# A change to a kernel

A Trainium2 kernel in raw Bass. Each change is traced through the code before it is run; then its result is given, and at the end why.

## The inputs

From the reference program:

~~~python
D_MODEL = 1024
BATCH = 1
SEQ = 256
DEPTH = 1
MOBA_HEADS = 8
MOBA_HEAD_DIM = 64
MOBA_WIDTH = MOBA_HEADS * MOBA_HEAD_DIM
MOBA_BLOCK = 256
MOBA_TOPK = 3
MOBA_QCHUNK = 16
HGRN_HEADS = 4
HGRN_EXPAND = 128
HGRN_HEAD_DIM = 128
HGRN_WIDTH = HGRN_HEADS * HGRN_EXPAND
HGRN_CHUNK = 64
IN_SIZES = (MOBA_WIDTH, MOBA_WIDTH, MOBA_WIDTH,
            HGRN_WIDTH, HGRN_WIDTH, HGRN_WIDTH, HGRN_WIDTH,
            D_MODEL, D_MODEL)
IN_COLS = sum(IN_SIZES)
PEER_HEADS = 8
PEER_NKEYS = 128
PEER_EXPERTS = PEER_NKEYS * PEER_NKEYS
PEER_KEY_DIM = 128
PEER_HALF = PEER_KEY_DIM // 2
PEER_TOPK = 16
PEER_TOKEN_CHUNK = 512
DEEPNORM_ALPHA = (2.0 * DEPTH) ** 0.25
DEEPNORM_BETA = (8.0 * DEPTH) ** -0.25
LN_EPS = 1e-5
RMS_EPS = 1e-6
kernel_name = "hybrid_moba_hgrn2_peer_deepnorm_adaln"
F32 = jnp.float32
_drawn_inputs = setup_inputs
def setup_inputs(seed: int = 0) -> dict:
    key = jax.random.key(seed)
    ks = jax.random.split(key, 20)
    D, L = D_MODEL, DEPTH
    n = jax.random.normal
    return {
        'x': n(ks[0], (BATCH, SEQ, D), F32),
        'c': n(ks[1], (BATCH, D), F32),
        'w_ada': n(ks[2], (L, D, 6 * D), F32) * (0.5 * D ** -0.5),
        'b_ada': n(ks[3], (L, 6 * D), F32) * 0.01,
        'w_in': n(ks[4], (L, D, IN_COLS), F32) * D ** -0.5,
        'w_branch_a': n(ks[5], (L, MOBA_WIDTH, D), F32) * (MOBA_WIDTH ** -0.5 * DEEPNORM_BETA),
        'w_branch_b': n(ks[6], (L, HGRN_WIDTH, D), F32) * (HGRN_WIDTH ** -0.5 * DEEPNORM_BETA),
        'w_out': n(ks[7], (L, D, D), F32) * (D ** -0.5 * DEEPNORM_BETA),
        'hgrn_lb': 1.0 + 0.1 * n(ks[8], (L + 1, HGRN_WIDTH), F32),
        'hgrn_norm_g': 1.0 + 0.01 * n(ks[9], (L, HGRN_WIDTH), F32),
        'ln1_g': 1.0 + 0.01 * n(ks[10], (L, D), F32),
        'ln1_b': 0.01 * n(ks[11], (L, D), F32),
        'peer_wq': n(ks[12], (L, D, PEER_HEADS * PEER_KEY_DIM), F32) * D ** -0.5,
        'peer_subkeys': n(ks[13], (L, PEER_HEADS, 2, PEER_NKEYS, PEER_HALF), F32) * PEER_HALF ** -0.5,
        'peer_u': n(ks[14], (L, PEER_EXPERTS, D), F32) * D ** -0.5,
        'peer_v': n(ks[15], (L, PEER_EXPERTS, D), F32) * DEEPNORM_BETA,
        'ln2_g': 1.0 + 0.01 * n(ks[16], (L, D), F32),
        'ln2_b': 0.01 * n(ks[17], (L, D), F32),
    }
def setup_inputs(seed=0):
    import zlib
    import numpy as np
    out = dict(_drawn_inputs(seed))
    spreads = {}
    factors = {'b_ada': 5.304,
     'hgrn_lb': 23.841,
     'hgrn_norm_g': 200.0,
     'ln1_g': 66.909,
     'ln1_b': 66.349,
     'ln2_g': 194.414,
     'ln2_b': 188.271,
     'w_branch_a': 2.78}
    for name, (base, spread) in spreads.items():
        noise = np.random.default_rng([zlib.crc32(name.encode()), seed]).standard_normal(out[name].shape)
        drawn = base * np.exp(spread * noise) if base else spread * noise
        out[name] = __import__('jax').numpy.asarray(drawn.astype(out[name].dtype))
    for name, factor in factors.items():
        out[name] = (out[name] * factor).astype(out[name].dtype)
    return out
~~~

## The kernel

This version passes the check below. Parts that the changes do not touch are left out, as marked.

~~~python
from contextlib import ExitStack
import concourse.bass as bass
from concourse import mybir
P = 128
F32 = mybir.dt.float32
F32R = mybir.dt.float32r
U32 = mybir.dt.uint32
I32 = mybir.dt.int32
ALU = mybir.AluOpType
ACT = mybir.ActivationFunctionType
AX = mybir.AxisListType.X
T = 256
TT = T // P
D = 1024
KC = D // P
# ... lines 16 to 20 left out
NK = 128
PH = 8
TOPK = 16
# ... lines 24 to 32 left out
NG = NK // 2
RING = 4
FIRST = 6
FW = 256 * FIRST
# ... lines 37 to 43 stand in the diff
POOL_PIECES = 22
EXP_AFTER = (8, 16, 28, 38)
NORMAL_AT = 79
INDEX_AFTER = 40
# ... lines 48 to 56 stand in the diff
    return sum(1 for p in OH_AT if p // 2 <= g)
# ... lines 58 to 64 stand in the diff
    return m + 1 if m < ADDED else m
def used(b, h=1):
    return 2 * (b - FIRST) + h + 1
def evac_count(b):
    mine = b in DVE_EVAC
    return sum(1 for x in range(b + 1) if (x in DVE_EVAC) == mine)
def ada_at(b):
# ... lines 72 to 78 left out
    assert first >= ADA_TILES
    return out
def layer(nc, xT_d, x_d, c_d, ada1_d, ada3_d, w_ada_d, b_cols_d, b_ada_d, w1_d, ws_d, lb_d, norm_g_d, ln1_g_d, ln1_b_d, ln1_cols_d,
          keys_d, u_d, v_d, u_rows_d, ln2_g_d, ln2_b_d, x1_d, gates_d, out_d):
    with ExitStack() as ctx:
        base = nc.sbuf_base + (-nc.sbuf_base) % 64
        def sb(name, at, shape, dt=F32):
            return nc.alloc_sbuf_tensor_at(name, [P] + list(shape), dt, offset=base + 4 * at)
        def sem(name):
            return ctx.enter_context(nc.semaphore(name))
        raw = sb("raw", 0, [RING, 1024])
        w_hi = sb("w_hi", 4096, [RING, 1024], F32R)
        w_lo = sb("w_lo", 8192, [RING, 1024], F32R)
        a_hi = sb("a_hi", 12288, [KC, T], F32R)
        a_lo = sb("a_lo", 14336, [KC, T], F32R)
        SM, AR = 16384, 17344
        small_at = [SM]
        def small(name, n, dt=F32):
            at = small_at[0]
            small_at[0] += -(-n // 8) * 8
            assert small_at[0] <= AR
            return sb(name, at, [n], dt)
        ident = small("ident", P)
        iota = small("iota", P)
        c_col = small("c_col", KC)
        c_sig = small("c_sig", KC)
        sc_col = small("sc_col", KC)
        ones_col = small("ones_col", 1)
        ones_pp = small("ones_pp", P)
        token = small("token", 1)
        lb_raw = small("lb_raw", 2 * HG)
        lb_max = small("lb_max", HG)
        lb_e = small("lb_e", 2 * HG)
        lb_col = small("lb_col", HG)
        om_lb = small("om_lb", HG)
        mod1 = small("mod1", 2 * KC)
        b_cols = small("b_cols", 2 * KC)
        mod2 = small("mod2", 2 * KC)
        mod2_sum = small("mod2_sum", 2 * KC)
        decay = small("decay", HG * NCH)
        rmax = small("rmax", 2 * TT)
        rsum = small("rsum", 2 * TT)
        rinv = small("rinv", 2 * TT)
        sumsq = small("sumsq", TT * HG)
        rms = small("rms", TT * HG)
        rms_i = small("rms_i", TT * HG)
        ln_cols = small("ln_cols", 4 * KC)
        sb_cols = small("sb_cols", KC)
        warm = small("warm", 1)
        bn = small("bn", TT * 4 * 6)
        mv = small("mv", TT * 2)
        std = small("std", TT)
        rstd = small("rstd", TT)
        shift1 = small("shift1", 1)
# ... lines 133 to 139 stand in the diff
        raw1 = [sb(f"raw1_{s}", AR + 11264 + FW * s, [FW]) for s in range(CHUNK_SLOTS)]
        hi1 = [sb(f"hi1_{s}", AR + 3072 + FW * s, [FW], F32R) for s in range(2)]
        lo1 = [sb(f"lo1_{s}", AR + (6144, 32768)[s], [FW], F32R) for s in range(2)]
        ada1 = [sb(f"ada1_{s}", AR + (0, 8192, 19456)[s], [2, D]) for s in range(CHUNK_SLOTS)]
# ... lines 144 to 168 left out
        sc_row = sb("sc_row", AR + 26624, [D])
        x_nat = sb("x_nat", AR + 12800, [TT, D])
# ... lines 171 to 177 left out
        gt1 = sb("gt1", AR + 10240, [D])
# ... lines 179 to 181 left out
        x1 = sb("x1", AR + 8192, [TT, D])
        h2f = sb("h2f", AR + 20480, [KC, T])
        qpT = sb("qpT", AR + 20480, [PH, T])
        keys = sb("keys", AR + 27648, [PH, 2 * NK])
        R0 = AR + 32768
        s_cut = sb("s_cut", R0 + 256, [2, NK])
        cand = sb("cand", R0 + 512, [TOPK, TOPK])
        c_cut = sb("c_cut", R0 + 768, [TOPK * TOPK])
        top_i = sb("top_i", R0 + 1024, [4, 2, TOPK], U32)
        pos = sb("pos", R0 + 1152, [4, TOPK], U32)
        posf = sb("posf", R0 + 1216, [8, TOPK])
        top_v = sb("top_v", R0 + 1536, [2, TOPK])
# ... lines 194 to 220 stand in the diff
        ln2_b = sb("ln2_b", E0 + 4096, [D])
        z2 = sb("z2", E0 + 5120, [TT, D])
# ... lines 223 to 233 stand in the diff
            bank = pv[0] if t == 1 and k in (2, 3) else px[2 * t + k // 4]
            return bank[:, (k % 4) * P:(k % 4 + 1) * P]
        def acc_bank(b):
            return p1[b] if b < FIRST else pw[b % 2]
        iota_p = pv[0][:, 0:P]
        top_b = pv[0][:, P:P + TOPK]
        top_f = pv[0][:, P + TOPK:P + 9 * TOPK].rearrange("p (x k) -> p x k", k=TOPK)
        pos2 = pv[0][:, P + 9 * TOPK:P + 17 * TOPK].bitcast(U32)
        raw_landed = [sem(f"raw_landed{s}") for s in range(RING)]
# ... lines 243 to 290 left out
        score_done, score_used = sem("score_done"), sem("score_used")
        best_ready, gate_exp, gate_ready = sem("best_ready"), sem("gate_exp"), sem("gate_ready")
        zero_ready, zero_landed = sem("zero_ready"), sem("zero_landed")
# ... lines 294 to 302 stand in the diff
        wsplit_hi, wsplit_lo = sem("wsplit_hi"), sem("wsplit_lo")
        end_landed, y_done = sem("end_landed"), sem("y_done")
        x1_back = sem("x1_back")
# ... lines 306 to 308 left out
        block = ctx.enter_context(nc.Block())
# ... lines 310 to 317 left out
        def _(sp):
            def load_piece(m):
                if m - RING == ADDED:
                    sp.wait_ge(hi_ready, ADDED + 1)
                elif m >= RING:
                    sp.wait_ge(lo_ready, lo_count(m - RING))
                sp.dma_start(raw[:, m % RING], piece_src(m)).then_inc(raw_landed[m % RING], 16)
# ... lines 325 to 363 left out
            for b in range(FIRST + 2, NA):
# ... lines 365 to 374 left out
                if b == WQ:
                    sp.wait_ge(keys_cleared, 1)
                    for half in range(2):
                        q = slice(half * DH, (half + 1) * DH)
                        sp.dma_start(keys[q, :, half * NK:(half + 1) * NK], keys_d[q]).then_inc(keys_landed, 16)
            def load_gates(n):
                if n >= 2:
                    sp.wait_ge(w_gated, G_ROWS * (n - 1))
# ... lines 383 to 385 left out
            for m in range(UP, VP + NK):
                if m == UP + 2 * INDEX_AFTER + 6:
                    sp.wait_ge(sp_named, 1)
                    sp.wait_ge(gate_ready, 2 * TT)
                    for k in range(QUADS):
                        q = slice(k * NS, (k + 1) * NS)
                        sp.dma_start(sp_idx[q, :], sp_place[T1:P, q]).then_inc(sp_landed, 16)
                        sp.dma_start(sp_gate[q, :], gate[1][T1:P, :, :].rearrange("p h k -> p (h k)")[:, q]).then_inc(sp_landed, 16)
                if m == VP:
                    sp.wait_ge(scattered, 16 * PH * TOPK)
                    sp.wait_ge(oh_used, OH)
# ... lines 397 to 402 left out
                if GT2_LOAD <= r < GT2_LOAD + 4 * KC and (r - GT2_LOAD) % 4 == 0:
                    k = (r - GT2_LOAD) // 4
                    if k == 0:
                        sp.wait_ge(piece_used, VP + GT2_ROW)
                    if k >= 2:
                        sp.wait_ge(gt2_summed, k - 1)
                    sp.dma_start(ada2[k % 2][:, :], w_ada_d[k * P:(k + 1) * P, 3 * D:4 * D]).then_inc(ada2_landed[k % 2], 16)
# ... lines 410 to 419 left out
        def _(pool):
            n = [0]
            def link(ins):
                n[0] += 1
                ins.then_inc(pool_chain, 1)
                pool.wait_ge(pool_chain, n[0])
            def split_lo(m):
                pool.wait_ge(hi_ready, m + 1)
                nc.gpsimd.tensor_tensor(w_lo[:, m % RING], raw[:, m % RING], w_hi[:, m % RING].bitcast(F32), ALU.subtract) \
# ... lines 429 to 432 left out
            link(nc.gpsimd.memset(ident[:, :], 0.0))
            nc.gpsimd.affine_select(out=ident[:, :], in_=ident[:, :], compare_op=ALU.not_equal, fill=1.0,
                                    base=0, pattern=[[-1, P]], channel_multiplier=1).then_inc(consts, 1)
            link(nc.gpsimd.iota(dist[:, 0:P].bitcast(I32), pattern=[[-1, P]], base=0, channel_multiplier=1))
            link(nc.gpsimd.iota(dist[:, P:3 * P].bitcast(I32), pattern=[[-1, 2 * P]], base=P, channel_multiplier=1))
            link(nc.gpsimd.tensor_copy(dist[:, :], dist[:, :].bitcast(I32)))
            link(nc.gpsimd.affine_select(out=dist[:, 0:P], in_=dist[:, 0:P], compare_op=ALU.is_ge, fill=FAR,
                                         base=0, pattern=[[-1, P]], channel_multiplier=1))
            nc.gpsimd.affine_select(out=dist[:, P:3 * P], in_=dist[:, P:3 * P], compare_op=ALU.is_ge, fill=FAR,
                                    base=P, pattern=[[-1, 2 * P]], channel_multiplier=1).then_inc(consts, 1)
            link(nc.gpsimd.iota(token[:, :].bitcast(I32), pattern=[[0, 1]], base=0, channel_multiplier=1))
            nc.gpsimd.tensor_copy(token[:, :], token[:, :].bitcast(I32))
            link(nc.gpsimd.iota(iota[:, :].bitcast(I32), pattern=[[1, P]], base=0, channel_multiplier=0))
            nc.gpsimd.tensor_copy(iota[:, :], iota[:, :].bitcast(I32)).then_inc(consts, 1)
# ... lines 447 to 450 left out
            table = gates_d.rearrange("(n i f) o -> n i (f o)", i=P, n=ZERO_DMAS)
            def clear(first, last):
                for n in range(first, last):
                    pool.wait_ge(lo_ready, 4 + 46 * n // ZERO_DMAS)
                    pool.dma_start(table[n].rearrange("i (a f) -> i a f", f=ZERO),
                                   zero[:, :].unsqueeze(1).broadcast_to([P, NK * P // ZERO // ZERO_DMAS, ZERO])) \
# ... lines 457 to 460 left out
            nc.gpsimd.affine_select(out=aT[:, :, :, :].rearrange("p a h t -> p (a h) t"),
                                    in_=aT[:, :, :, :].rearrange("p a h t -> p (a h) t"),
                                    compare_op=ALU.is_ge, fill=0.0, base=0,
# ... lines 464 to 469 left out
            pool.dma_start(w_lo[:, ADDED % RING], piece_src(ADDED), accum_op=ALU.add).then_inc(lo_added, 16)
# ... lines 471 to 478 left out
            for h in range(PH):
                if h % 4 == 0:
                    pool.wait_ge(gate_ready, h // 4 + 1)
                if h:
                    pool.wait_ge(scattered, 16 * TOPK * h)
                for k in range(TOPK):
# ... lines 485 to 506 stand in the diff
            pool.dma_start(ln1_g[:, :], ln1_g_d.partition_broadcast(P)).then_inc(x1_back, 16)
            pool.dma_start(ln1_b[:, :], ln1_b_d.partition_broadcast(P)).then_inc(x1_back, 16)
            pool.dma_start(gt2_b[:, :], b_ada_d[0:1, 5 * D:6 * D].rearrange("a n -> (a n)").partition_broadcast(P)) \
                .then_inc(gt2_bias_landed, 16)
            pool.dma_start(ln2_g[:, :], ln2_g_d.partition_broadcast(P)).then_inc(end_landed, 16)
            pool.dma_start(ln2_b[:, :], ln2_b_d.partition_broadcast(P)).then_inc(end_landed, 16)
# ... lines 513 to 520 stand in the diff
                q = slice(half * 512, (half + 1) * 512)
                pool.wait_ge(zn_ready, half + 1)
                nc.gpsimd.tensor_tensor(z2[:, 0, q], z2[:, 0, q], ln2_g[:, q], ALU.mult).then_inc(z2_scaled, 1)
                pool.wait_ge(z2_scaled, 2 * half + 1)
# ... lines 525 to 528 left out
        def _(act):
            def copy(out, in_, **kw):
                return nc.scalar.activation(out, in_, ACT.Copy, **kw)
            def split_hi(m):
                act.wait_ge(raw_landed[m % RING], 16 * (m // RING + 1))
                if m >= RING:
                    act.wait_ge(piece_used, m - RING + 1)
                if m == ADDED:
                    copy(w_lo[:, m % RING], raw[:, m % RING], scale=-1.0).then_inc(neg_ready, 1)
                copy(w_hi[:, m % RING], raw[:, m % RING]).then_inc(hi_ready, 1)
            def take_query(r):
                act.wait_ge(piece_used, used(WQ + r))
                copy(qpT[:, 2 * r:2 * r + 2], pw[r % 2][:, :].rearrange("p (c t) -> p c t", c=2)).then_inc(act_took, 1)
# ... lines 542 to 547 left out
            def split_hi1(c):
# ... lines 549 to 551 left out
                copy(hi1[c % 2][:, :], raw1[c % CHUNK_SLOTS][:, :]).then_inc(hi1_ready, 1)
            for half in range(2):
                act.wait_ge(sc_row_done, half + 1)
                copy(sc_row[:, half * 512:(half + 1) * 512], (pw[0], px[0])[half][:, :]).then_inc(sc_row_ready, 1)
            act.wait_ge(raw1_landed[0], 16)
            copy(hi1[0][:, 0:FW // 2], raw1[0][:, 0:FW // 2]).then_inc(hi1_ready, 1)
            for c in range(KC):
# ... lines 559 to 564 left out
                if c == 0:
                    act.wait_ge(raw1_head_landed, 16)
                    copy(hi1[0][:, FW // 2:FW], raw1[0][:, FW // 2:FW]).then_inc(hi1_ready, 1)
# ... lines 568 to 574 left out
            for e in range(FIRST):
# ... lines 576 to 582 left out
                else:
                    copy(vh[:, r], src[:, :]).then_inc(act_took, 1)
            for b in range(FIRST + 2, NA):
# ... lines 586 to 591 left out
                if VA <= e < VA + 2:
                    r = e - VA
                    copy(va[:, :, r * 256:(r + 1) * 256], pw[s][:, :].rearrange("p (a n) -> p a n", a=TT)).then_inc(act_took, 1)
# ... lines 595 to 603 left out
                for lo, dst in ((GA, sig_a), (GB, sig_b)):
                    if lo <= e < lo + 4:
                        r = e - lo
                        copy(dst[:, 2 * r:2 * r + 2], pw[s][:, :].rearrange("p (c t) -> p c t", c=2)).then_inc(act_took, 1)
# ... lines 608 to 629 left out
                if b == 15:
                    for t, src in enumerate((pv[1], px[3])):
                        act.wait_ge(kl_done, t + 1)
                        copy(kl_nat[:, t], src[:, :].rearrange("p (h t) -> p h t", h=HG)).then_inc(kl_ready, 1)
                if b == 19:
                    for t, src in enumerate((px[3], pv[0])):
                        act.wait_ge(o_done, t + 1)
                        copy(o_nat[:, t], src[:, :]).then_inc(o_copied, 1)
                h = b - 13
                if 0 <= h < HEADS:
                    act.wait_ge(s_max, h + 1)
                    x = h % 2
                    for t, q in enumerate((slice(0, P), slice(P, 3 * P))):
                        last = nc.scalar.activation(prob[:, x, q], prob[:, x, q], ACT.Exp,
                                                    bias=rmax[:, 2 * x + t:2 * x + t + 1],
                                                    accum_out=rsum[:, 2 * x + t:2 * x + t + 1])
                    last.then_inc(p_exp, 1)
                h = b - 14
                if 0 <= h < HEADS:
# ... lines 649 to 651 left out
                    copy(pT[:, :], px[1][:, 0:3 * P]).then_inc(pT_ready, 1)
# ... lines 653 to 655 left out
                for h in range(1, HEADS, 2):
                    if b == h + 15:
                        act.wait_ge(pv_done, h + 1)
                        copy(yaT[:, h // 2], px[2][:, 0:T]).then_inc(ya_copied, 1)
# ... lines 660 to 664 left out
                if b == 22:
                    act.wait_ge(ya_copied, HEADS // 2)
                    copy(y_hi[:, 0:4], yaT[:, :, :]).then_inc(act_hi, 1)
# ... lines 668 to 672 left out
                if BRANCH <= e < BRANCH + 4:
                    r = e - BRANCH
                    act.wait_ge(mix_ready, r + 1)
                    copy(m_hi[:, 2 * r:2 * r + 2], mix[:, :].rearrange("p (c t) -> p c t", c=2)).then_inc(m_hi_ready, 1)
# ... lines 677 to 679 left out
                if e == WOUT + 3:
# ... lines 681 to 688 left out
                    def h2_hi(t, half):
                        q = slice(half * 4, half * 4 + 4)
                        copy(a_hi[:, q, t * P:(t + 1) * P], h2f[:, q, t * P:(t + 1) * P]).then_inc(h2_hi_ready, 1)
                    root(0)
                    act.wait_ge(shift1_ready, 1)
                    for half in range(2):
                        q = slice(half * 512, (half + 1) * 512)
# ... lines 696 to 720 left out
            split_hi(UP + 2)
            take_query(3)
            split_hi(UP + 3)
            def split_w(v):
# ... lines 725 to 731 stand in the diff
                copy(W[:, row:NK, t:t + 4], px[n % 4][:, :].rearrange("p (t j) -> p j t", t=4)[:, row:NK]) \
                    .then_inc(g_upper_taken, 1)
            for g in range(NG):
# ... lines 735 to 750 stand in the diff
                src = pw[g % 2][:, 0:2 * TD].rearrange("p (j t) -> p j t", j=2)
                left = TD - 4 * taken(g)
                last = nc.scalar.activation(W[:, 2 * g:2 * g + 2, 0:left], src[:, :, 0:left], ACT.Gelu)
                if left < TD:
                    last = nc.scalar.activation(src[:, :, left:TD], src[:, :, left:TD], ACT.Gelu)
                last.then_inc(u_out, 1)
                split_hi(UP + 2 * g + 5)
                if 2 * g + 1 in OH_AT:
                    take_upper(OH_AT.index(2 * g + 1))
                for n in range(2 * TT):
                    if g == EXP_AFTER[n]:
                        h = slice(n % 2 * 4, n % 2 * 4 + 4)
                        act.wait_ge(best_ready, n + 1)
                        if n == 3:
                            copy(ident_r[:, :], ident[:, :])
                            for wide, part in ((rep_hi, a_hi), (rep_lo, a_lo)):
                                copy(wide[:, :, :, :], part[:, :, TD:T].unsqueeze(2).broadcast_to([P, KC, QUADS, NS]))
                        nc.scalar.activation(gate[n // 2][:, h], gate[n // 2][:, h], ACT.Exp).then_inc(gate_exp, 1)
# ... lines 769 to 778 stand in the diff
            nc.scalar.activation(warm[:, :], ones_col[:, :], ACT.Sqrt)
            for t in range(TT):
                act.wait_ge(var2_ready, t + 1)
                nc.scalar.activation(std[:, t:t + 1], std[:, t:t + 1], ACT.Sqrt).then_inc(std2_ready, 1)
# ... lines 783 to 787 left out
                else:
                    act.wait_ge(rstd_ready, 1)
                    copy(z2[:, 1, 0:512], px[2][:, :], scale=rstd[:, 1:2]).then_inc(zn_ready, 1)
        @block.tensor
        def _(pe):
# ... lines 793 to 798 left out
            def weights(m):
                return w_hi[:, m % RING], w_lo[:, m % RING]
            def columns_piece(m, out, act_chunk=0, chunks=KC, cols=P, halves=None, x_hi=a_hi, x_lo=a_lo):
# ... lines 802 to 811 left out
                for c in range(cols // P):
                    q = slice(c * P, (c + 1) * P)
# ... lines 814 to 817 left out
            def rows_piece(b, h, x_hi, x_lo, late=False):
                hi, lo = (w.rearrange("p (k c) -> p k c", k=KC // 2) for w in weights(2 * (b - FIRST) + h))
                for t in range(TT):
                    q = slice(t * P, (t + 1) * P)
# ... lines 822 to 828 left out
            def rows_block(b, x_hi, x_lo):
                for t, bk in enumerate((pw[b % 2], pv[b % 2])):
                    q = slice(t * P, (t + 1) * P)
# ... lines 832 to 975 left out
            for b in range(FIRST, NA):
                for h in range(2):
# ... lines 978 to 997 left out
                    elif b < WOUT:
# ... lines 999 to 1002 left out
                        columns_piece(m, (pw, pv)[h][b % 2], act_chunk=HG * h, chunks=HG, cols=2 * P,
# ... lines 1004 to 1009 left out
            def scores(n):
                t, c = divmod(n, PH // 2)
                if t == 0:
                    pe.wait_ge(act_took, evac_count(WQ + c))
                else:
                    pe.wait_ge(score_used, 2 * c + 2)
# ... lines 1016 to 1019 left out
            def u_piece(g, e):
# ... lines 1021 to 1030 left out
                three(pw[g % 2][:, e * TD:(e + 1) * TD], [(hi[:, k], lo[:, k], a_hi[:, k, 0:TD], a_lo[:, k, 0:TD])
                                                          for k in range(KC)]).then_inc(piece_used, 1)
            def transposed():
                pe.wait_ge(gate_ready, 2 * TT)
                for a, src in enumerate((ij[1][:, 0], ij[1][:, 1], gate[1][:, :, :])):
                    last = nc.tensor.transpose(pv[1][:, a * P:(a + 1) * P], src.rearrange("p h k -> p (h k)"), ident[:, :])
# ... lines 1037 to 1052 stand in the diff
                for y in range(4):
                    last = nc.tensor.matmul(px[n % 4][:, y * P:(y + 1) * P], oh_i[n % 2][:, y], oh_j[n % 2][:, y],
                                            start=True, stop=True)
                last.then_inc(oh_used, 1)
# ... lines 1057 to 1059 left out
            for g in range(NG):
                for e in range(2):
                    u_piece(g, e)
                    if 2 * g + e in OH_AT:
                        one_hots(OH_AT.index(2 * g + e))
                if g in SCORES_AFTER:
# ... lines 1066 to 1079 stand in the diff
                pe.wait_ge(lo_ready, lo_count(VP + v))
                pe.wait_ge(wsplit_lo, v + 1)
            pe.wait_ge(g_lower_taken, OH)
            pe.wait_ge(g_upper_taken, OH)
            for v in range(NK - RING):
# ... lines 1085 to 1088 left out
                if v == GT2_ADD:
                    pe.wait_ge(gt2_summed, KC)
                    for half in range(2):
                        last = nc.tensor.matmul(pw[half][:, :], ones_pp[:, :], gt2_acc[:, half * 512:(half + 1) * 512],
                                                start=True, stop=True)
                    last.then_inc(gt2_done, 1)
# ... lines 1095 to 1101 stand in the diff
            v_part(NK - RING, 0, (1,))
            v_ready(NK - 1)
            v_part(NK - 1, 0, (0,)).then_inc(y_done, 1)
            for v in range(NK - RING + 1, NK):
                last = v_part(v, 0, (1,))
            last.then_inc(y_done, 1)
            for half in range(2):
                for v in range(NK - RING, NK):
# ... lines 1110 to 1112 left out
        def _(dve):
            v = nc.vector
            chain = {"n": 0, "at": None}
            def link(ins):
                chain["n"] += 1
                ins.then_inc(dve_chain, 1)
                dve.wait_ge(dve_chain, chain["n"] if chain["at"] is None else chain["at"] + chain["n"])
# ... lines 1120 to 1122 left out
            def split_lo(m):
                dve.wait_ge(hi_ready, m + 1)
                v.tensor_tensor(w_lo[:, m % RING], raw[:, m % RING], w_hi[:, m % RING].bitcast(F32), ALU.subtract).then_inc(lo_ready, 1)
# ... lines 1126 to 1138 left out
            def split_lo1(c):
# ... lines 1140 to 1142 left out
                v.tensor_tensor(lo1[c % 2][:, :], raw1[c % CHUNK_SLOTS][:, :], hi1[c % 2][:, :].bitcast(F32), ALU.subtract) \
                    .then_inc(lo1_ready, 1)
            def split_lo1_half(h):
                q = slice(h * FW // 2, (h + 1) * FW // 2)
                dve.wait_ge(hi1_ready, h + 1)
                v.tensor_tensor(lo1[0][:, q], raw1[0][:, q], hi1[0][:, q].bitcast(F32), ALU.subtract).then_inc(lo1_ready, 1)
# ... lines 1149 to 1158 left out
            def h_lo(c):
                dve.wait_ge(h_hi_ready, c + 1)
                v.tensor_tensor(a_lo[:, c], xT[:, c], a_hi[:, c].bitcast(F32), ALU.subtract).then_inc(h_lo_ready, 1)
# ... lines 1162 to 1186 left out
            for b in range(FIRST, NA):
# ... lines 1188 to 1229 left out
                if b == 8:
# ... lines 1231 to 1235 left out
                    v.tensor_tensor(q_e[:, :].rearrange("p (n c) -> p n c", c=CH), bc,
                                    bc[:, :, CH // 2:CH // 2 + 1].broadcast_to(full), ALU.subtract).then_inc(d_ready, 1)
                    v.tensor_tensor(k_l[:, :].rearrange("p (n c) -> p n c", c=CH),
                                    bc[:, :, CH - 1:CH].broadcast_to(full), bc, ALU.subtract).then_inc(d_ready, 1)
# ... lines 1240 to 1288 left out
                if b == 22:
                    dve.wait_ge(act_hi, 2)
                    v.tensor_tensor(y_lo[:, 0:4], yaT[:, :, :], y_hi[:, 0:4].bitcast(F32), ALU.subtract).then_inc(act_lo, 1)
# ... lines 1292 to 1336 left out
                if e == WQ - 1:
# ... lines 1338 to 1352 left out
                    def h2_lo(t, half):
                        k = slice(half * 4, half * 4 + 4)
                        dve.wait_ge(h2_hi_ready, 2 * half + t + 1)
                        v.tensor_tensor(a_lo[:, k, t * P:(t + 1) * P], h2f[:, k, t * P:(t + 1) * P],
                                        a_hi[:, k, t * P:(t + 1) * P].bitcast(F32), ALU.subtract).then_inc(h2_lo_ready, 1)
# ... lines 1358 to 1402 left out
            def lower_half(i):
# ... lines 1404 to 1406 left out
                v.match_replace(s_cut[:, 1], top_v[:, 1, 0:8], s[1], NEG).then_inc(score_used, 1)
# ... lines 1408 to 1411 left out
            def candidates(i):
                dve.wait_ge(score_used, i + 1)
# ... lines 1414 to 1441 left out
            full = [P, 8, TOPK, TOPK]
            def matches():
                need(at["places"])
                at["hit"] = go(v.tensor_tensor(eq[:, :, :, :], posf[:, :, :].unsqueeze(3).broadcast_to(full),
                                               iota16.unsqueeze(1).unsqueeze(1).broadcast_to(full), ALU.is_equal))
            def keyed():
                need(at["named"])
                need(at["hit"])
                at["key"] = go(v.tensor_tensor(eq[:, :, :, :], eq[:, :, :, :], top_f.unsqueeze(2).broadcast_to(full), ALU.mult))
            def names(t, n):
                need(at["key"])
                at["last"] = go(v.tensor_reduce(ij[t][:, :, 4 * n:4 * n + 4].rearrange("p a h k -> p h a k"),
                                                eq[:, :, :, :].rearrange("p (h a) k c -> p h a k c", a=2), AX, ALU.add))
            at = {}
            steps = (upper_half, lower_half, candidates, best_eight, next_eight)
            def gates(t, n):
                h = slice(4 * n, 4 * n + 4)
                need(at["last"])
                v.tensor_tensor(gate[t][:, h], best[t][:, h], best[t][:, h, 0:1].broadcast_to([P, 4, TOPK]), ALU.subtract) \
                    .then_inc(best_ready, 1)
                if t == 0:
                    need(go(v.tensor_scalar(place_f[:, h], ij[0][:, 1, h], float(P), token[:, 0:1], ALU.mult, ALU.add)))
                    v.scalar_tensor_tensor(place[:, h], ij[0][:, 0, h], float(P * P), place_f[:, h], ALU.mult, ALU.add)
                elif n == 1:
                    v.scalar_tensor_tensor(sp_place[:, :].rearrange("p (h k) -> p h k", h=PH), ij[1][:, 1], float(P), ij[1][:, 0],
                                           ALU.mult, ALU.add).then_inc(sp_named, 1)
            def normal(t, n):
                h, q = slice(4 * n, 4 * n + 4), slice(t * PH + 4 * n, t * PH + 4 * n + 4)
                dve.wait_ge(gate_exp, 2 * t + n + 1)
                need(go(v.tensor_reduce(gsum[:, q], gate[t][:, h], AX, ALU.add)))
                need(go(v.reciprocal(ginv[:, q], gsum[:, q])))
                v.tensor_tensor(gate[t][:, h], gate[t][:, h], ginv[:, q].unsqueeze(2).broadcast_to([P, 4, TOPK]),
                                ALU.mult).then_inc(gate_ready, 1)
            def one_hots(n):
                k, t = n % 2, T1 - 4 * n - 4
                if n == 0:
                    dve.wait_ge(idx_ready, 1)
                if n >= 2:
                    dve.wait_ge(oh_used, n - 1)
# ... lines 1481 to 1486 left out
            def take_lower(n):
                rows, t = OH_AT[n] // 2 * 2, TD - 4 * n - 4
                dve.wait_ge(g_upper_taken, n + 1)
                dve.wait_ge(u_out, OH_AT[n] // 2)
                w = W[:, 0:rows, t:t + 4]
                v.tensor_tensor(w, px[n % 4][:, :].rearrange("p (t j) -> p j t", t=4)[:, 0:rows], w, ALU.mult) \
                    .then_inc(g_lower_taken, 1)
            def gate_u(g):
                dve.wait_ge(u_out, g + 1)
                dve.wait_ge(g_upper_taken, taken(g))
                w = W[:, 2 * g:2 * g + 2, TD - 4 * taken(g):TD]
# ... lines 1498 to 1504 stand in the diff
                if i == 3:
                    places()
                    matches()
# ... lines 1508 to 1514 left out
            for i in range(PH - 1, TT * PH):
# ... lines 1516 to 1519 left out
                if i == PH:
                    normal(0, 1)
                if i % 4 == 3:
                    t, n = i // PH, i // 4 % 2
# ... lines 1524 to 1532 left out
            def gate_w(r):
                dve.wait_ge(g_landed[r // G_ROWS % 2], 16 * (r // G_ROWS // 2 + 1))
                dve.wait_ge(u_out, r // 2 + 1)
                v.tensor_tensor(W[:, r, 0:P], W[:, r, 0:P], g_row[:, r % (2 * G_ROWS)], ALU.mult).then_inc(w_gated, 1)
            def split_w(r):
# ... lines 1538 to 1544 stand in the diff
                        split_w(r)
                split_lo(UP + p + 3)
                if p == NORMAL_AT:
                    normal(1, 0)
                    normal(1, 1)
                if p == OH_AT[0] - 3:
                    one_hots(0)
                    one_hots(1)
                if p in OH_AT:
                    n = OH_AT.index(p)
                    take_lower(n)
# ... lines 1556 to 1561 stand in the diff
                    gate_u(p // 2)
            split_lo(VP + 3)
            gate_w(RING)
            for r in range(RING, NK):
                if r + 1 < NK:
# ... lines 1567 to 1581 stand in the diff
                        ins = v.scalar_tensor_tensor(sp_acc[:, :], row[:, :], sp_w[:, c:c + 1], sp_acc[:, :], ALU.mult, ALU.add)
                    ins.then_inc(sp_added, 1)
                if GT2_SUM <= r < GT2_SUM + 4 * KC and (r - GT2_SUM) % 4 == 0:
                    k = (r - GT2_SUM) // 4
# ... lines 1586 to 1593 left out
                if r == GT2_ADD + 4:
                    dve.wait_ge(gt2_done, 1)
                    dve.wait_ge(gt2_bias_landed, 16)
                    for half in range(2):
                        q = slice(half * 512, (half + 1) * 512)
# ... lines 1599 to 1612 stand in the diff
                dve.wait_ge(y_done, 2 * t + half + 1)
                link(v.tensor_tensor(y[:, :], y[:, :], gt2_b[:, q], ALU.mult))
                link(v.scalar_tensor_tensor(y[:, :], x1_b[:, t, q], ALPHA, y[:, :], ALU.mult, ALU.add))
# ... lines 1616 to 1629 left out
            v.scalar_tensor_tensor(px[2][:, :], px[2][:, :], mv[:, 2:3], ln2_g[:, 0:512], ALU.subtract, ALU.mult)
# ... lines 1631 to 1633 left out
            link(v.scalar_tensor_tensor(px[3][:, :], px[3][:, :], mv[:, 2:3], ln2_g[:, 512:1024], ALU.subtract, ALU.mult))
            v.scalar_tensor_tensor(z2[:, 1, 512:1024], px[3][:, :], rstd[:, 1:2], ln2_b[:, 512:1024], ALU.mult, ALU.add) \
                .then_inc(z2_ready, 1)
def kernel(**inputs):
# ... lines 1638 to 1649 left out
    qa, ka, va, hq, hf, hi, hg, ga, gb = np.split(w_in, cuts, axis=1)
    br = [a[k][0].reshape(HG, P, 4, 256).transpose(2, 1, 0, 3).reshape(4, P, 1, 1024) for k in ("w_branch_a", "w_branch_b")]
    w1 = np.concatenate([hf, hq, hi], axis=1).reshape(KC, P, FW)
    ada1, ada3 = (a["w_ada"][0][:, q:q + 2 * D].reshape(D, 2, KC, P).transpose(2, 3, 1, 0) for q in (0, 3 * D))
    ws = np.concatenate([columns(qa), columns(ka), rows(va), rows(hg),
                         columns(ga), columns(gb), np.concatenate(br, axis=2).reshape(4, P, 2048),
                         rows(a["w_out"][0]), columns(a["peer_wq"][0])])
    u = a["peer_u"][0].reshape(P, NG, 2, KC, P).transpose(1, 4, 2, 3, 0).reshape(NG, P, 2048)
    v = a["peer_v"][0].reshape(P, NK, D).transpose(1, 0, 2)
    u_rows = a["peer_u"][0].reshape(P, NK, D).transpose(1, 0, 2).reshape(NK * P, D)
    arrays = {
        "xT": a["x"][0].T, "x": a["x"][0], "c": a["c"][0].reshape(KC, P).T, "ada1": ada1, "ada3": ada3, "w_ada": a["w_ada"][0][:, 2 * D:],
        "b_cols": a["b_ada"][0, 0:2 * D].reshape(2, KC, P).transpose(2, 1, 0).reshape(P, 2 * KC), "b_ada": a["b_ada"],
        "w1": w1, "ws": ws, "lb": a["hgrn_lb"].reshape(2, HG, P).transpose(2, 0, 1).reshape(P, 2 * HG),
        "norm_g": a["hgrn_norm_g"][0], "ln1_g": a["ln1_g"][0], "ln1_b": a["ln1_b"][0],
        "ln1_cols": np.concatenate([y.reshape(KC, P).T for y in (a["ln1_b"][0], a["ln1_g"][0], a["b_ada"][0, 3 * D:4 * D],
                                                                 a["b_ada"][0, 4 * D:5 * D])], axis=1),
        "keys": a["peer_subkeys"][0].transpose(1, 3, 0, 2).reshape(P, PH, NK),
# ... lines 1668 to 1678 left out
~~~

## The check

Each version is built for the chip and then run in the instruction-level simulator with its race detector on. The run must end, and the outputs must be finite and agree with the reference within bounds. A version can fail by a data race, a semaphore race, a deadlock, NaN or inf, wrong values, a read of memory that it has not written, or a refusal by the build. The simulator fills memory that was never written with NaN and refuses most reads of bytes that still belong to an earlier tile.

## Change 1, to the kernel above

~~~diff
--- before.py
+++ after.py
@@ -37,7 +37,7 @@
 UP = 2 * (NA - FIRST)
 VP = UP + NK
 SCORES_AFTER = (4, 8, 11, 14)
-NS = 32
+NS = 16
 TD = T - NS
 T1 = TD - P
 QUADS = P // NS
@@ -48,9 +48,10 @@
 OH = T1 // 4
 OH_AT = [86 + 13 * n // 8 for n in range(OH)]
 GA_U = OH_AT[0] // 2
-SUM_AT = [4 + 7 * c // 4 for c in range(NS)]
-GELU_AT = SUM_AT[-1] + 2
-ADD_AT = [GELU_AT + 4 + 7 * c // 4 for c in range(NS)]
+DOT_AT = [4 + 5 * c // 2 for c in range(NS)]
+GELU_AT = DOT_AT[-1] + 1
+ADD_AT = [GELU_AT + 8 + 3 * c for c in range(NS)]
+X1_AT = 106
 ZERO = 256
 ZERO_DMAS = 16
 def taken(g):
@@ -58,7 +59,7 @@
 ADA_W, ADA_SLOTS = 1024, 4
 ADA_TILES = 3 * KC
 CHUNK_SLOTS = 3
-GT2_ROW, GT2_LOAD, GT2_SUM, GT2_ADD = 66, 70, 72, 112
+GT2_ROW, GT2_LOAD, GT2_SUM, GT2_ADD = 62, 70, 72, 112
 G_ROWS = 4
 ADDED = 2 * (WQ - FIRST) + 1
 def lo_count(m):
@@ -133,7 +134,7 @@
         shift = small("shift", 1)
         gsum = small("gsum", TT * PH)
         ginv = small("ginv", TT * PH)
-        sel = small("sel", NS)
+        sel = small("sel", 32)
         sp_idx = small("sp_idx", NS, I32)
         sp_gate = small("sp_gate", NS)
         sp_w = small("sp_w", NS)
@@ -194,27 +195,25 @@
         best = [sb("best0", R0 + 1712, [PH, TOPK]), sb("best1", R0 + 2816, [PH, TOPK])]
         ij = [sb("ij0", R0 + 1840, [2, PH, TOPK]), sb("ij1", R0 + 2560, [2, PH, TOPK])]
         X0 = AR + NK * TD
-        eq = sb("eq", X0 + 1024, [8, TOPK, TOPK])
-        gate = [sb("gate0", X0 + 3328, [PH, TOPK]), sb("gate1", R0 + 2432, [PH, TOPK])]
-        place = sb("place", X0 + 3456, [PH, TOPK], I32)
-        sp_place = sb("sp_place", X0 + 3584, [P], I32)
-        ident_r = sb("ident_r", X0 + 3840, [P], F32R)
-        h2_rep = sb("h2_rep", X0, [D])
-        rep_hi = sb("rep_hi", X0 + 1024, [KC, QUADS, NS], F32R)
-        rep_lo = sb("rep_lo", X0 + 2048, [KC, QUADS, NS], F32R)
-        sp_acc = sb("sp_acc", X0, [D])
-        sp_row = [sb(f"sp_row{k}", X0 + 1024 * (k + 1), [D]) for k in range(3)]
+        eq = sb("eq", X0, [8, TOPK, TOPK])
+        rep_hi = sb("rep_hi", X0, [KC, QUADS, NS], F32R)
+        rep_lo = sb("rep_lo", X0 + 1024, [KC, QUADS, NS], F32R)
+        sp_row = [sb(f"sp_row{k}", X0 + 1024 * k, [D]) for k in range(2)]
+        ident_r = sb("ident_r", R0 + 2944, [P], F32R)
+        sp_place = sb("sp_place", AR + (NK - 3) * TD, [P], I32)
+        gate = [sb("gate0", AR + (NK - 2) * TD, [PH, TOPK]), sb("gate1", R0 + 2432, [PH, TOPK])]
+        place = sb("place", AR + (NK - 1) * TD, [PH, TOPK], I32)
         place_f = sb("place_f", R0 + 2096, [PH, TOPK])
         zero = sb("zero", AR + 35328, [ZERO])
         W = sb("W", AR, [NK, TD])
         oh_i = [sb(f"oh_i{k}", AR + 32768 + 1024 * k, [4, P]) for k in range(2)]
         oh_j = [sb(f"oh_j{k}", AR + 32768 + 1024 * k + 512, [4, P]) for k in range(2)]
-        ws_hi = sb("ws_hi", AR + 32768, [RING, TD], F32R)
-        ws_lo = sb("ws_lo", AR + 33664, [RING, TD], F32R)
+        ws_hi = sb("ws_hi", AR + 32768, [RING, T], F32R)
+        ws_lo = sb("ws_lo", AR + 33792, [RING, T], F32R)
         idx = sb("idx", AR + 34816, [3, P])
-        g_row = sb("g_row", AR + 34560, [2 * G_ROWS, P])
-        assert base + 4 * (R0 + 2944) <= nc.sbuf_usable_end
-        E0, E_ROWS = AR, 42
+        g_row = sb("g_row", AR + 34816, [2 * G_ROWS, P])
+        assert base + 4 * (R0 + 3072) <= nc.sbuf_usable_end
+        E0, E_ROWS = AR, 40
         x1_b = sb("x1_b", E0, [TT, D])
         gt2_b = sb("gt2_b", E0 + 2048, [D])
         ln2_g = sb("ln2_g", E0 + 3072, [D])
@@ -223,11 +222,13 @@
         ln1_g = sb("ln1_g", E0 + 7168, [D])
         ln1_b = sb("ln1_b", E0 + 8192, [D])
         ada2 = [sb(f"ada2_{s}", AR + 12288 + 1024 * s, [D]) for s in range(2)]
+        sp_acc = sb("sp_acc", AR + 9216, [D])
         gt2_acc = sb("gt2_acc", AR + 10240, [D])
         def bank(name):
             return ctx.enter_context(nc.psum_tensor(name, [P, 512], F32))
         pw = [bank("pw0"), bank("pw1")]
-        pv = [bank("pv0"), bank("pv1")]
+        pv_two = ctx.enter_context(nc.psum_tensor("pv", [P, 1024], F32))
+        pv = [pv_two[:, 0:512], pv_two[:, 512:1024]]
         px = [bank("px0"), bank("px1"), bank("px2"), bank("px3")]
         p1 = [pw[1], pv[0], pv[1], px[1], px[2], px[3]]
         def x1_columns(t, k):
@@ -294,9 +295,9 @@
         idxT_done, idx_ready = sem("idxT_done"), sem("idx_ready")
         scattered = sem("scattered")
         g_landed = [sem(f"g_landed{s}") for s in range(2)]
-        sp_named, sp_landed, sp_prod, sp_summed, sp_added = (sem(s) for s in (
-            "sp_named", "sp_landed", "sp_prod", "sp_summed", "sp_added"))
-        sp_row_landed = [sem(f"sp_row_landed{k}") for k in range(3)]
+        sp_named, sp_landed, sp_summed, sp_added = (sem(s) for s in (
+            "sp_named", "sp_landed", "sp_summed", "sp_added"))
+        sp_row_landed = [sem(f"sp_row_landed{k}") for k in range(2)]
         u_out, u_gated, w_gated = sem("u_out"), sem("u_gated"), sem("w_gated")
         oh_ready, oh_used, g_lower_taken, g_upper_taken = (sem(s) for s in (
             "oh_ready", "oh_used", "g_lower_taken", "g_upper_taken"))
@@ -485,22 +486,15 @@
                     nc.gpsimd.indirect_dma_start(gates_d, bass.IndirectOffsetOnAxis(ap=place[:, h, k:k + 1], axis=0),
                                                  gate[0][:, h, k:k + 1], None, compute_op=ALU.add).then_inc(scattered, 16)
             def fetch(table, x):
-                nc.gpsimd.indirect_dma_start(sp_row[x % 3][:, :], None, table, bass.IndirectOffsetOnAxis(
-                    ap=sp_idx[:, x % NS:x % NS + 1], axis=0)).then_inc(sp_row_landed[x % 3], 16)
-            def fetched(x):
-                pool.wait_ge(sp_row_landed[x % 3], 16 * (x // 3 + 1))
+                nc.gpsimd.indirect_dma_start(sp_row[x % 2][:, :], None, table, bass.IndirectOffsetOnAxis(
+                    ap=sp_idx[:, x % NS:x % NS + 1], axis=0)).then_inc(sp_row_landed[x % 2], 16)
             pool.wait_ge(scattered, 16 * TOPK * PH)
             pool.wait_ge(sp_landed, 32 * QUADS)
-            pool.wait_ge(idx_ready, 3)
-            for c in range(NS + 2):
-                if c < NS:
-                    if c >= 3:
-                        pool.wait_ge(sp_summed, c - 2)
-                    fetch(u_rows_d, c)
+            pool.wait_ge(idxT_done, 2)
+            for c in range(NS):
                 if c >= 2:
-                    fetched(c - 2)
-                    nc.gpsimd.tensor_tensor(sp_row[(c - 2) % 3][:, :], sp_row[(c - 2) % 3][:, :], h2_rep[:, :], ALU.mult) \
-                        .then_inc(sp_prod, 1)
+                    pool.wait_ge(sp_summed, c - 1)
+                fetch(u_rows_d, c)
             pool.wait_ge(piece_used, VP + E_ROWS)
             pool.wait_ge(x1_spilled, 16)
             pool.dma_start(x1_b[:, :, :], x1_d.rearrange("(a p) n -> p a n", p=P)).then_inc(x1_back, 16)
@@ -513,8 +507,8 @@
             pool.wait_ge(sp_summed, NS)
             v_rows = v_d.rearrange("j i d -> (j i) d")
             for c in range(NS):
-                if c >= 3:
-                    pool.wait_ge(sp_added, c - 1)
+                if c >= 2:
+                    pool.wait_ge(sp_added, c)
                 fetch(v_rows, NS + c)
             pool.wait_ge(end_landed, 32)
             for half in range(2):
@@ -725,7 +719,7 @@
                 act.wait_ge(w_gated, v + 1)
                 if v >= RING:
                     act.wait_ge(piece_used, VP + v - RING + 1)
-                copy(ws_hi[:, v % RING], W[:, v]).then_inc(wsplit_hi, 1)
+                copy(ws_hi[:, v % RING, 0:TD], W[:, v]).then_inc(wsplit_hi, 1)
             def take_upper(n):
                 act.wait_ge(oh_used, n + 1)
                 row, t = OH_AT[n] // 2 * 2, TD - 4 * n - 4
@@ -735,16 +729,15 @@
                 if g == 8:
                     act.wait_ge(x1_spilled, 16)
                 if g == NG - 1:
+                    act.wait_ge(scattered, 16 * PH * TOPK)
                     for r in range(RING):
                         split_w(r)
                 split_hi(UP + 2 * g + 4)
+                if g == NG - 2:
+                    act.wait_ge(sp_landed, 32 * QUADS)
                 if g == INDEX_AFTER + 1:
                     act.wait_ge(idxT_done, 1)
                     copy(idx[:, :, :], pv[1][:, 0:3 * P].rearrange("p (a t) -> p a t", a=3)).then_inc(idx_ready, 1)
-                if g == INDEX_AFTER + 2:
-                    act.wait_ge(idxT_done, 2)
-                    for half in range(2):
-                        copy(h2_rep[:, half * 512:(half + 1) * 512], px[2 + half][:, :]).then_inc(idx_ready, 1)
                 if 2 * g in OH_AT:
                     take_upper(OH_AT.index(2 * g))
                 act.wait_ge(piece_used, UP + 2 * g + 2)
@@ -769,10 +762,6 @@
             for v in range(NK - RING):
                 split_hi(VP + v + RING)
                 split_w(v + RING)
-                if v in SUM_AT:
-                    c = SUM_AT.index(v)
-                    act.wait_ge(sp_prod, c + 1)
-                    copy(sp_row[c % 3][:, :], sp_row[c % 3][:, :], accum_out=sp_w[:, c:c + 1]).then_inc(sp_summed, 1)
                 if v == GELU_AT:
                     act.wait_ge(sp_summed, NS)
                     nc.scalar.activation(sp_w[:, :], sp_w[:, :], ACT.Gelu).then_inc(sp_summed, 1)
@@ -1037,16 +1026,14 @@
                 last.then_inc(idxT_done, 1)
             def repeated():
                 pe.wait_ge(gate_exp, 2 * TT)
-                pe.wait_ge(score_used, TT * PH)
+                pe.wait_ge(idx_ready, 1)
                 for k in range(KC):
-                    out = px[2 + k // 4][:, (k % 4) * P:(k % 4 + 1) * P]
+                    out = pv[k // 4][:, (k % 4) * P:(k % 4 + 1) * P]
                     for x, part in enumerate((rep_hi, rep_lo)):
                         last = nc.tensor.matmul(out, part[:, k].rearrange("p q t -> p (q t)"), ident_r[:, :], start=x == 0, stop=x == 1)
                 last.then_inc(idxT_done, 1)
             def one_hots(n):
                 pe.wait_ge(oh_ready, n + 1)
-                if n == 2:
-                    pe.wait_ge(idx_ready, 3)
                 if n >= 4:
                     pe.wait_ge(g_lower_taken, n - 3)
                     pe.wait_ge(g_upper_taken, n - 3)
@@ -1066,14 +1053,15 @@
                     scores(4 + SCORES_AFTER.index(g))
                 if g == INDEX_AFTER:
                     transposed()
+                if g == INDEX_AFTER + 2:
                     repeated()
             def v_part(v, t, halves=(0, 1)):
                 m = VP + v
                 hi, lo = weights(m)
-                q = slice(P * t, (P, TD)[t])
+                q = slice(P * t, P * t + P)
                 for x, (l, r) in enumerate(((ws_hi, hi), (ws_hi, lo), (ws_lo, hi))):
                     for half in halves:
-                        last = nc.tensor.matmul(px[2 * t + half][0:(P, T1)[t], :], l[:, v % RING, q], r[:, half * 512:(half + 1) * 512],
+                        last = nc.tensor.matmul(px[2 * t + half][:, :], l[:, v % RING, q], r[:, half * 512:(half + 1) * 512],
                                                 start=v == 0 and x == 0, stop=v == NK - 1 and x == 2)
                 return last
             def v_ready(v):
@@ -1095,7 +1083,8 @@
             pe.wait_ge(sp_named, 1)
             pe.wait_ge(sp_added, NS + 1)
             for half in range(2):
-                nc.tensor.matmul(px[2 + half][T1:P, :], sel[:, :], sp_acc[:, half * 512:(half + 1) * 512], start=True, stop=True)
+                nc.tensor.matmul(px[2 + half][P - 32:P, :], sel[:, :], sp_acc[:, half * 512:(half + 1) * 512],
+                                 start=False, stop=False)
             for v in range(NK - RING, NK - 1):
                 v_ready(v)
                 v_part(v, 0, (0,))
@@ -1498,7 +1487,8 @@
                 v.tensor_tensor(w, pw[g % 2][:, 0:2 * TD].rearrange("p (j t) -> p j t", j=2)[:, :, TD - 4 * taken(g):TD], w, ALU.mult) \
                     .then_inc(u_gated, 1)
             dve.wait_ge(zero_landed, 16 * ZERO_DMAS)
-            v.tensor_reduce(sel[:, :], ident[:, :].rearrange("p (q t) -> p t q", q=QUADS), AX, ALU.add)
+            v.memset(sel[:, 0:32 - NS], 0.0)
+            v.tensor_reduce(sel[:, 32 - NS:32], ident[:, :].rearrange("p (q t) -> p t q", q=QUADS), AX, ALU.add)
             for i in range(PH - 1):
                 for step in steps:
                     step(i)
@@ -1538,7 +1528,7 @@
                 dve.wait_ge(wsplit_hi, r + 1)
                 if r >= RING:
                     dve.wait_ge(piece_used, VP + r - RING + 1)
-                v.tensor_tensor(ws_lo[:, r % RING], W[:, r], ws_hi[:, r % RING].bitcast(F32), ALU.subtract).then_inc(wsplit_lo, 1)
+                v.tensor_tensor(ws_lo[:, r % RING, 0:TD], W[:, r], ws_hi[:, r % RING, 0:TD].bitcast(F32), ALU.subtract).then_inc(wsplit_lo, 1)
             for p in range(m - UP - 3, 2 * NG):
                 if p == 2 * NG - 1:
                     for r in range(RING):
@@ -1556,6 +1546,9 @@
                     if n + 2 < OH:
                         one_hots(n + 2)
                 if p == 2 * NG - 3:
+                    dve.wait_ge(oh_used, OH)
+                    v.memset(ws_hi[:, :, TD:T].bitcast(F32), 0.0)
+                    v.memset(ws_lo[:, :, TD:T].bitcast(F32), 0.0)
                     for r in range(RING):
                         gate_w(r)
                 if p % 2 and p // 2 >= GA_U:
@@ -1567,15 +1560,22 @@
                     gate_w(r + 1)
                 split_lo(VP + r)
                 split_w(r)
+                if r in DOT_AT:
+                    c = DOT_AT.index(r)
+                    row = sp_row[c % 2]
+                    dve.wait_ge(idxT_done, 2)
+                    dve.wait_ge(sp_row_landed[c % 2], 16 * (c // 2 + 1))
+                    v.tensor_tensor_reduce(row[:, :], row[:, :], pv_two[:, :], 1.0, 0.0, ALU.mult, ALU.add, sp_w[:, c:c + 1]) \
+                        .then_inc(sp_summed, 1)
                 if r in ADD_AT:
                     c = ADD_AT.index(r)
-                    x = NS + c
-                    row = sp_row[x % 3]
+                    row = sp_row[c % 2]
                     if c == 0:
+                        dve.wait_ge(sp_landed, 32 * QUADS)
                         dve.wait_ge(sp_summed, NS + 1)
                         v.tensor_tensor(sp_w[:, :], sp_w[:, :], sp_gate[:, :], ALU.mult).then_inc(sp_added, 1)
                     dve.wait_ge(sp_added, c + 1)
-                    dve.wait_ge(sp_row_landed[x % 3], 16 * (x // 3 + 1))
+                    dve.wait_ge(sp_row_landed[c % 2], 16 * ((NS + c) // 2 + 1))
                     if c == 0:
                         ins = v.tensor_scalar(sp_acc[:, :], row[:, :], sp_w[:, 0:1], None, ALU.mult)
                     else:
@@ -1599,14 +1599,13 @@
                         ins = v.tensor_tensor(gt2_b[:, q], pw[half][:, :], gt2_b[:, q], ALU.add)
                     ins.then_inc(gt2_added, 1)
                     dve.wait_ge(gt2_added, 1)
-                if r == 88:
+                if X1_AT <= r < X1_AT + 4:
+                    t = (r - X1_AT) % TT
                     dve.wait_ge(x1_back, 48)
-                    for t in range(TT):
-                        last = v.tensor_tensor(x1_b[:, t], x1_b[:, t], ln1_g[:, :], ALU.mult)
-                    link(last)
-                    for t in range(TT):
-                        last = v.tensor_tensor(x1_b[:, t], x1_b[:, t], ln1_b[:, :], ALU.add)
-                    link(last)
+                    if r < X1_AT + TT:
+                        link(v.tensor_tensor(x1_b[:, t], x1_b[:, t], ln1_g[:, :], ALU.mult))
+                    else:
+                        link(v.tensor_tensor(x1_b[:, t], x1_b[:, t], ln1_b[:, :], ALU.add))
             dve.wait_ge(end_landed, 32)
             def residual(t, half):
                 y, q = px[2 * t + half], slice(half * 512, (half + 1) * 512)
~~~

### Trace

1. The hunks, in order.
- Constants: `NS` 32 to 16; the context lines rederive `TD`, `T1`, `QUADS`, `OH`, `OH_AT`.
- Schedule: `SUM_AT` becomes `DOT_AT`; `GELU_AT` and `ADD_AT` change; `X1_AT` is new; `GT2_ROW` is 62.
- `sel` is fixed at 32 columns.
- SBUF map: `eq`, `rep_hi`, `rep_lo` and two `sp_row` slots at `X0`; `ident_r` at `R0 + 2944`; `sp_place`, `gate0`, `place` inside the last three rows of `W`; `ws_hi`/`ws_lo` are `T` wide; `g_row` moves.
- `sp_acc` at `AR + 9216`; `pv` becomes one two-bank PSUM tensor.
- Semaphores: `sp_prod` goes, and `sp_row_landed` has two members.
- Pool: fetches use two slots, and the multiply goes.
- ACT: waits on `scattered` and `sp_landed` near the end of the U phase; the `h2_rep` copy and accumulation go.
- PE: `repeated` writes `pv` at `INDEX_AFTER + 2`; `v_part` uses full 128 columns; the `sel` matmul accumulates.
- DVE: `sel` padding, `ws` padding memsets behind `oh_used`, the dot product, the split LN1 affine.

2. The derived constants. `TD = T - NS` = 240. `T1 = TD - P` = 112. `QUADS` = 8. `OH = T1 // 4` = 28 (it was 24). `NG` = 64, so the U phase has pieces p = 0..127.
`OH_AT = [86 + 13 * n // 8 for n in range(OH)]` gives n=0: 86; n=1: 87; n=12: 86+19=105; n=23: 86+37=123; n=24: 86+39=125; n=25: 86+40=126; n=26: 86+42=128; n=27: 86+43=129.
With 24 entries the list ended at 123. With 28, the last two entries lie outside 0..127. Is any consumer able to reach 128 or 129?

3. Consumers of `OH_AT`.
PE: `for g in range(NG): for e in range(2): u_piece(g, e); if 2 * g + e in OH_AT: one_hots(...)`. The largest `2 * g + e` is 127, so `one_hots(n)` runs for n = 0..25, which is 26 calls. Each ends `last.then_inc(oh_used, 1)`, so `oh_used` tops out at 26.
ACT: `if 2 * g in OH_AT` and `if 2 * g + 1 in OH_AT` give 26 calls of `take_upper`, so `g_upper_taken` ends at 26.
DVE: `for p in range(m - UP - 3, 2 * NG)` with `if p in OH_AT` gives 26 calls of `take_lower`, so `g_lower_taken` ends at 26.
No printed line handles 128 or 129.

4. Waits on the full count. PE after the U phase: `pe.wait_ge(g_lower_taken, OH)` and `pe.wait_ge(g_upper_taken, OH)` need 28 against 26. DVE, new: `if p == 2 * NG - 3: dve.wait_ge(oh_used, OH)`, at p = 125, needs 28.
At that point DVE has issued `split_lo(UP + 128)`, `take_lower(24)` and `one_hots(26)`; its queue then stops. PE can finish piece 126: `one_hots(25)` needs `oh_ready` 26, issued when DVE handled n=23 at p=123. That takes `oh_used` to 26 and no further.
Even if the two outlying entries were folded into range, entry 126 already follows p = 125. `one_hots(25)` on PE does not need DVE past 125, so that alone would not close a cycle. The two missing calls do: nothing left can raise `oh_used`. DVE never leaves p = 125.

5. Does anything earlier fail? First the space. `R0` = 17344 + 32768 = 50112 words; the new top is (50112 + 3072) × 4 = 212736 bytes past `base`. Usable space is about 208 KiB = 212992 bytes on the SBUF page of the Trainium skill, so the assert holds if `base` is at most 256 bytes. The value of `nc.sbuf_base` is not printed, so this stays a small risk.

6. Layout. `X0 = AR + 30720`; `eq` takes 8·16·16 = 2048 words and ends exactly at `R0`. `rep_hi` and `rep_lo` are 8·8·16 = 1024 words each and share that space. ACT writes them after `act.wait_ge(best_ready, 4)`, and `gates(1, 1)` raises that after `need(at["last"])`, the last `eq` read.
`sp_place` is at row 125 of `W`, `gate0` at 126, `place` at 127, 128 words each, so columns 0..127. `take_upper` writes `W[:, row:NK, t:t + 4]` with t = 236 − 4n; the smallest t is 128 at n = 27, so it misses them. The Gelu writes of rows 124..127 come under `sp_landed` (g = 62) and `scattered` (g = 63), whose counts match: 16 DMAs × 16 = 256 = `32 * QUADS`, and 128 scatters × 16. `keys` ends at `AR + 29696`, below row 125 at `AR + 30000`. These close.

7. `repeated` now writes `pv[0]` and `pv[1]`. `pv[1]` is read by the `idx` copy; `pe.wait_ge(idx_ready, 1)` orders that. `pv[0]` holds `iota_p`, `top_f` and `pos2`; the gate chain's reads finish before `gate_exp` reaches 4. Does DVE's `one_hots` still read `iota_p` after g = 42? Its body (before lines 1481 to 1486) is left out, so a conflict there cannot be settled. It would show earlier than step 4 if it existed.
The removed `idx_ready` ≥ 3 wait in PE's `one_hots` guarded `px[2]` while `h2_rep` was copied out. `px` no longer carries that data, so the wait may go.

8. Pool and `sp_row`. `fetch` over `rep_hi` waits `idxT_done` 2, raised by the last `repeated` matmul. Slot reuse: c ≥ 2 waits `sp_summed` ≥ c − 1, so the dot of fetch c − 2 is done. Landed counts: dot c waits `16 * (c // 2 + 1)`, and add c waits `16 * ((16 + c) // 2 + 1)`; both agree with two alternating slots.
In the second pass, `sp_added` ≥ c releases slot c − 2, since the gate product supplies the first count. The dots and the second pass lie after the stall.

9. Operands. `sel` is `[P, 32]`, output partitions 96..127, a legal quadrant start. The dot has one PSUM tensor input and one SBUF input, within the VectorE rule of the Trainium skill's PSUM page. `tensor_reduce` into `sel[:, 16:32]` with q = 8, t = 16 fits. `px[2 + half]` gets all 128 rows, with `ws` columns 240..255 zeroed by the memsets that sit behind the wait of step 4. No build refusal is evident.

10. Weighing. The step 4 stall is certain on every schedule: `OH` is 28, but only 26 one-hot groups fall in pieces 0..127, so `dve.wait_ge(oh_used, OH)` at p = 125 and PE's `g_lower_taken` wait can never be met. The unseen `iota_p` use and the value of `base` are lesser possibilities that would come first. The forecast is a hang.

Verdict before the run: it deadlocks (chance of passing: 2 in 100).

### Result

The version deadlocked.

~~~text
DeadlockException: Deadlock detected!
simulate(): machine quiescent with 6 timeline(s) still parked — deadlock:
  Core 0: SP is stuck at I-666 (DMACopy, kernel.py:385): oh_used (Sem237) is 26 and must be >= 28. Everything found on this core that adds to it has run; PE I-8883 (Matmult, kernel.py:1041) is the last in program order.
  Core 0: PE is stuck at I-8911 (EventSemaphore, just before kernel.py:1064): g_lower_taken (Sem238) is 24 and must be >= 28. DVE I-12320 (TensorTensor, kernel.py:1481) would add 1, but comes 2 instructions after I-12317, where DVE is stuck; 1 more instruction would add to it. What has yet to be added would bring it only to 26.
  Core 0: ACT is stuck at I-2684 (EventSemaphore, just before kernel.py:525): raw_landed0 (Sem100) is 736 and must be >= 752. SP I-669 (DMACopy, kernel.py:325) would add 16, but comes 2 instructions after I-666, where SP is stuck; 31 more instructions would add to it.
  Core 0: PL is stuck at I-1534 (RegisterMove, just before kernel.py:489): sp_summed (Sem229) is 0 and must be >= 1. ACT I-2974 (Activation, kernel.py:767) would add 1, but comes 192 instructions after I-2684, where ACT is stuck; 16 more instructions would add to it.
  Core 0: DVE is stuck at I-12317 (TensorTensor, kernel.py:1114): hi_ready (Sem104) is 184 and must be >= 185. ACT I-2685 (Activation, kernel.py:525) would add 1, but comes 1 instruction after I-2684, where ACT is stuck; 127 more instructions would add to it.
~~~

## Trying a fix

Steps 2 to 4 found it: `oh_used` stops at 26 of 28. SP's `oh_used` wait at `m == VP` also withholds piece 184, parking ACT and then DVE in `split_lo`, before `take_lower(24)`. All 28 entries must precede `gate_w` at p = 125; slope 7/5 ends at 123.

~~~diff
--- before.py
+++ after.py
@@ -47,5 +47,5 @@
 INDEX_AFTER = 40
 OH = T1 // 4
-OH_AT = [86 + 13 * n // 8 for n in range(OH)]
+OH_AT = [86 + 7 * n // 5 for n in range(OH)]
 GA_U = OH_AT[0] // 2
 DOT_AT = [4 + 5 * c // 2 for c in range(NS)]
~~~

Entries stay distinct: 25 gives 121, 27 gives 123. DVE supplies the last `oh_ready` at 121, so PE reaches 28 without piece 184; every `take_lower` precedes `gate_w`, so `split_w` reads finished rows. Denser groups add no cyclic wait in the printed lines. The V phase is newly exercised: `g_row` rows 0 to 3 now cover `gate[1]`, whose `sp_gate` reads SP does not await, and the left-out `iota_p` use remains open. Chance of passing: 69 in 100.

The patched version passed the check.

The run confirms that the denser list lets the whole kernel finish correctly in the simulator; the patched version was not run on a chip. It cures the fault and keeps the whole change, giving up spacing: up to three groups follow consecutive pieces.

"`g_row` rows 0 to 3 now cover `gate[1]`": only row 3 does; before the change, row 5 did. That SP does not await those reads is a guess at left-out lines.

## Why change 1 failed

A wait above the total of all increments never ends. The total comes from matching `OH_AT` against the piece loop, while the waits take `OH` from `NS`; the change altered the length and left the slope. In the kernel before the change, `OH` was 24 and every entry lay inside the loop, so calls and waits agreed. The rule is in the code and the message; a chip would hang too.

The trace in hindsight. The forecast was right. Steps 2 to 4 decided it, but missed that SP's wait stops first.

Step 4: "DVE has issued `split_lo(UP + 128)`, `take_lower(24)` and `one_hots(26)`" is false: DVE is stuck in that `split_lo`, with `g_lower_taken` at 24.
Step 3: "`g_lower_taken` ends at 26" is false: it stops at 24; 26 is its bound. "`g_upper_taken` ends at 26" is false in the same way: ACT is stuck in `split_hi(UP + 2 * g + 4)` at g = 62, before `take_upper(24)`, so that count stops at 24 too.
Step 4: "that alone would not close a cycle" is false: with n = 25 still at 126, DVE would issue `one_hots(27)` only at p = 126, after its own wait for 28 at p = 125 and after the `split_lo` that SP's wait for 28 holds up.

The patched version settles the space doubt of step 5 and, in the simulator, the `iota_p` doubt of step 7, which rested on left-out lines.

To carry over. When a constant that sizes a schedule list changes, recompute the list's last entries against the loop that looks them up, and check that, on every queue, nothing that the last increment needs comes after a wait for the full count.
